# A change to a kernel

A Trainium2 kernel in raw Bass. Each change is traced through the code before it is run; then its result is given, and at the end why.

## The inputs

From the reference program:

~~~python
D_MODEL = 1024
BATCH = 1
SEQ = 256
DEPTH = 2
N_MEM = 256
CONV_WIDTH = D_MODEL
CONV_KERNEL = 31
DIFF_HEADS = 8
DIFF_HEAD_DIM = D_MODEL // DIFF_HEADS // 2
ATTN_WIDTH = DIFF_HEADS * 2 * DIFF_HEAD_DIM
IN_COLS = 2 * CONV_WIDTH + 3 * ATTN_WIDTH + 2 * D_MODEL
Q_BLOCK = 128
ROPE_THETA = 10000.0
X_HEADS = 4
X_HEAD_DIM = D_MODEL // X_HEADS
N_GROUPS = 4
EXPERTS_PER_GROUP = 8
N_EXPERTS = N_GROUPS * EXPERTS_PER_GROUP
TOP_K = 2
EXPERT_FF = D_MODEL // 2
MOE_BLOCK = 128
RMS_EPS = 1e-6
LN_EPS = 1e-5
kernel_name = 'hybrid_conformer_diffattn_hmoe_encoder'
_drawn_inputs = setup_inputs
def setup_inputs(seed: int = 0) -> dict:
    key = jax.random.key(seed)
    ks = iter(jax.random.split(key, 40))
    def w(shape, fan_in):
        return jax.random.normal(next(ks), shape, jnp.float32) * (fan_in ** -0.5)
    def gain(shape):
        return 1.0 + 0.02 * jax.random.normal(next(ks), shape, jnp.float32)
    def small(shape, s):
        return s * jax.random.normal(next(ks), shape, jnp.float32)
    L, D = DEPTH, D_MODEL
    return {
        'x': jax.random.normal(next(ks), (BATCH, SEQ, D), jnp.float32),
        'mem': jax.random.normal(next(ks), (BATCH, N_MEM, D), jnp.float32),
        'positions': jnp.broadcast_to(jnp.arange(SEQ, dtype=jnp.int32), (BATCH, SEQ)),
        'norm_mix_g': gain((L, D)),
        'w_in': w((L, D, IN_COLS), D),
        'conv_dw': w((L, CONV_KERNEL, CONV_WIDTH), CONV_KERNEL),
        'conv_db': small((L, CONV_WIDTH), 0.02),
        'conv_ln_g': gain((L, CONV_WIDTH)),
        'conv_ln_b': small((L, CONV_WIDTH), 0.02),
        'w_conv_out': w((L, CONV_WIDTH, D), CONV_WIDTH),
        'lam_q1': small((L, DIFF_HEAD_DIM), 0.1),
        'lam_k1': small((L, DIFF_HEAD_DIM), 0.1),
        'lam_q2': small((L, DIFF_HEAD_DIM), 0.1),
        'lam_k2': small((L, DIFF_HEAD_DIM), 0.1),
        'subln_g': gain((L, 2 * DIFF_HEAD_DIM)),
        'w_attn_out': w((L, ATTN_WIDTH, D), ATTN_WIDTH),
        'w_out': w((L, D, D), D),
        'norm_mem_g': gain((L, D)),
        'norm_x_g': gain((L, D)),
        'w_xq': w((L, D, D), D),
        'w_xkv': w((L, D, 2 * D), D),
        'w_xo': w((L, D, D), D),
        'norm_ffn_g': gain((L, D)),
        'w_group': w((L, D, N_GROUPS), D),
        'b_group': small((L, N_GROUPS), 0.01),
        'w_router': w((L, D, N_EXPERTS), D),
        'b_router': small((L, N_EXPERTS), 0.01),
        'w1': w((L, N_EXPERTS, D, EXPERT_FF), D),
        'w3': w((L, N_EXPERTS, D, EXPERT_FF), D),
        'w2': w((L, N_EXPERTS, EXPERT_FF, D), EXPERT_FF),
        'final_norm_g': gain((D,)),
    }
def setup_inputs(seed=0):
    import zlib
    import numpy as np
    out = dict(_drawn_inputs(seed))
    spreads = {}
    factors = {'norm_x_g': 5.616, 'b_group': 3.303, 'final_norm_g': 2.925}
    for name, (base, spread) in spreads.items():
        noise = np.random.default_rng([zlib.crc32(name.encode()), seed]).standard_normal(out[name].shape)
        drawn = base * np.exp(spread * noise) if base else spread * noise
        out[name] = __import__('jax').numpy.asarray(drawn.astype(out[name].dtype))
    for name, factor in factors.items():
        out[name] = (out[name] * factor).astype(out[name].dtype)
    return out
~~~

## The kernel

This version passes the check below. Parts that the changes do not touch are left out, as marked.

~~~python
import math
from contextlib import ExitStack
import numpy as np
import concourse.bass as bass
from concourse import mybir
P = 128
F32 = mybir.dt.float32
F32R = mybir.dt.float32r
I32 = mybir.dt.int32
ALU = mybir.AluOpType
ACT = mybir.ActivationFunctionType
AX = mybir.AxisListType
LAYERS = 2
T = 256
TT = T // P
D = 1024
DC = D // P
# ... lines 18 to 25 left out
FF = D // 2
FC = FF // P
SLAB = 512
RING = 6
PAIRS = EXPERTS // 2
CAP = 32
MAX_PASSES = T // CAP
HALVES = D // SLAB
# ... lines 34 to 42 left out
C_ID = 0
C_TRI = C_ID + P
C_MEAN = C_TRI + P
C_IOTA = C_MEAN + P
C_THR = C_IOTA + CAP
# ... lines 48 to 56 stand in the diff
PROD = 3 * TURNS // 2
C_FWD = C_OML + LAYERS
C_INV = C_FWD + 3 * 2 * PROD
C_TAPS = C_INV + 2 * P
NCON = C_TAPS + 2 * PROD
RMS_EPS = 1e-6
# ... lines 63 to 68 left out
TURN_SLOTS = 9
EXTRA_SLOT = 9
FIRST_PAIRS = [(6, 7, 4, 8, 3, 2), (0, 1, 5, EXTRA_SLOT, 6, 7)]
PAIR_SLOTS = [(5, 6, 7, 4, 8, 2), (3, 0, 1, 5, 6, 7), (4, 8, 2, 3, 0, 1)]
KINDS = len(PAIR_SLOTS)
# ... lines 74 to 79 stand in the diff
SPLITS = 4
NQ = QUARTERS * len(SLABS)
BANKS = 8
VALUE_BANK = 6
MIX_BANK = 7
# ... lines 85 to 98 left out
def banks_of_jobs():
    where, used, at = {}, [0] * BANKS, [-1] * BANKS
    for n, job in enumerate(JOBS):
# ... lines 102 to 113 left out
        b = min(banks, key=lambda x: at[x])
        at[b] = n
# ... lines 116 to 121 left out
def last_quarters():
    at = {}
# ... lines 124 to 137 left out
class Chain:
    def __init__(self, eng, sem):
        self.eng, self.sem, self.n = eng, sem, 0
    def note(self, ins):
        ins.then_inc(self.sem, 1)
        self.n += 1
        return self.n
    def after(self, n):
        self.eng.wait_ge(self.sem, n)
    def link(self, ins):
        self.after(self.note(ins))
def constants():
# ... lines 150 to 152 left out
    c[:, C_SIGN] = np.where(p % (2 * HALF) < HALF, -1.0, 1.0)
    c[:, C_TRI:C_TRI + P] = (p[:, None] < p[None, :]) / D
    c[:, C_MEAN:C_MEAN + P] = 1.0 / D
# ... lines 156 to 170 left out
    for k in range(KERN):
        re, im = np.cos(angle * k), -np.sin(angle * k)
        c[k, C_TAPS:C_TAPS + 2 * PROD] = np.concatenate([re, im - re, re + im])
    c[:, C_IOTA:C_IOTA + CAP] = np.arange(CAP)
    c[:, C_THR:C_THR + MAX_PASSES - 1] = CAP * np.arange(1, MAX_PASSES)
# ... lines 176 to 183 stand in the diff
    return c
def encoder(nc, consts, x, mem, positions, norm_mix_g, w_in, conv_dw, conv_db, conv_ln_g, conv_ln_b, w_conv_out,
            lam_q1, lam_k1, lam_q2, lam_k2, subln_g, w_attn_out, w_out, norm_mem_g, norm_x_g, w_xq, w_xkv, w_xo,
            norm_ffn_g, w_group, b_group, w_router, b_router, w1, w3, w2, final_norm_g, out):
    with ExitStack() as ctx:
        def sb(name, shape, dt=F32):
            return ctx.enter_context(nc.sbuf_tensor(name, shape, dt))
        def sem(name):
            return ctx.enter_context(nc.semaphore(name))
        ring = sb("ring", [P, RING, DC * SLAB])
        ring_at = nc.sbuf_base - RING * DC * SLAB * 4
        h_u = sb("h_u", [P, 2, TT * D])
        h = h_u[:, 0, :].rearrange("p (s d) -> p s d", s=TT)
        uT = h_u[:, 1, :].rearrange("p (c t) -> p c t", c=DC)
        big = sb("big", [P, 7, DC * T])
        big_at = nc.sbuf_base - 7 * DC * T * 4
        memT = sb("memT", [P, DC, T])
        cst = sb("cst", [P, NCON])
        pk = sb("pk", [P, LAYERS, NPK])
        cur = sb("cur", [P, NPK])
        rope_cs = sb("rope_cs", [P, 2, T])
        work = sb("work", [P, 2304])
        small = sb("small", [P, 224])
# ... lines 207 to 213 stand in the diff
        wsplit = nc.alloc_sbuf_tensor_at("weight_split", [P, SPLITS, 2, DC * P], F32R,
                                         offset=ring_at + LAND * DC * SLAB * 4).ap()
        xsplit = nc.alloc_sbuf_tensor_at("operand_split", [P, 4, DC, T], F32R,
                                         offset=ring_at + LAND * DC * SLAB * 4 + SPLITS * quarter_bytes).ap()
        conv_hi = nc.alloc_sbuf_tensor_at("conv_high", [P, DC, T], F32R, offset=big_at + operand_bytes).ap()
        conv_lo = nc.alloc_sbuf_tensor_at("conv_low", [P, DC, T], F32R, offset=big_at + 3 * operand_bytes).ap()
        assert LAND * DC * SLAB * 4 + SPLITS * quarter_bytes + 4 * operand_bytes <= RING * DC * SLAB * 4
# ... lines 221 to 230 left out
        taps_in = big[0:KERN, 4, 0:D]
        taps_f = rows(6)
        fwd = [[cst[:, C_FWD + m * 2 * PROD:C_FWD + (m + 1) * 2 * PROD] for m in ms] for ms in ((0, 1), (2, 0))]
        inv = (cst[0:PROD + 1, C_INV:C_INV + P], cst[0:PROD, C_INV + P:C_INV + 2 * P])
        taps_m = cst[0:KERN, C_TAPS:C_TAPS + 2 * PROD]
# ... lines 236 to 246 left out
        uN = rows(6)
        memN = rows(3)
        ident = cst[:, C_ID:C_ID + P]
        tri = cst[:, C_TRI:C_TRI + P]
        mean_m = cst[:, C_MEAN:C_MEAN + P]
        iota = cst[:, C_IOTA:C_IOTA + CAP]
# ... lines 253 to 277 left out
        ss = small[:, 82:84]
# ... lines 279 to 290 left out
        def rt(*shape):
            n = int(np.prod(shape))
            a = rbuf[:, roff[0]:roff[0] + n]
            roff[0] += n
            if len(shape) == 1:
                return a
            names = "abcd"[:len(shape)]
            return a.rearrange(f"p ({' '.join(names)}) -> p {' '.join(names)}",
                               **{k: s for k, s in zip(names[:-1], shape[:-1])})
        logit = rt(TT, NR)
        m_g = rt(TT)
        d_g = rt(TT, GROUPS)
        e_g = rt(TT, GROUPS)
        g_w = rt(TT)
        eq_g = rt(TT, GROUPS)
        oh_g = rt(TT, GROUPS)
        mx_g = rt(TT)
        masked = rt(TT, EXPERTS)
        top1 = rt(TT)
        top2 = rt(TT)
        first = rt(TT, EXPERTS)
        mx_e = rt(TT)
        oh1 = rt(TT, EXPERTS)
        oh2 = rt(TT, EXPERTS)
        gap = rt(TT)
        e_gap = rt(TT)
        w_1 = rt(TT)
        w_2 = rt(TT)
        tok_w = rt(TT, EXPERTS)
        tok_w2 = rt(TT, EXPERTS)
        picked = rt(TT, EXPERTS)
        rank = rt(TT, EXPERTS)
        rbuf = work[:, 1024:2304]
        roff[0] = 0
        sel = rt(TT, 2, CAP)
        spread = rt(TT, 2, 2, CAP)
        xe = rt(DC, 2 * CAP)
        up_t = rt(FC, 2, CAP)
# ... lines 329 to 335 stand in the diff
        down_in = [sem(f"down_slabs_landed_kind_{t}") for t in range(KINDS)]
        first_up_in = [sem(f"up_slabs_landed_pair_{n}") for n in range(2)]
        first_down_in, second_down_in = sem("down_slabs_landed_pair_0"), [sem(f"down_halves_{k}_landed_pair_1") for k in range(2)]
        last_up_in = [sem(f"last_up_halves_{k}_landed") for k in range(2)]
        last_down_in = [sem(f"last_down_halves_{k}_landed") for k in range(2)]
        mixer_done = sem("mixer_buffers_free")
        slab_in = [sem(f"dense_slab_landed_{i}") for i in range(LAND)]
        freed = sem("expert_slots_freed")
        ident_in, cst_in, x_in, par_in, pos_in, mem_in, lam_in, sub_in, router_in = (sem(n) for n in (
            "identity_in", "consts_in", "x_in", "params_in", "pos_in", "mem_in", "lambdas_in", "subln_in", "router_params_in"))
        st_rows, st_pk, st_mss, st_mvar, st_msq, st_mn, st_mt, st_mg = (sem("setup_" + n) for n in (
            "rows_turned", "rows_kept", "mem_squares", "mem_variance", "mem_root", "mem_normed", "mem_turned",
            "mem_kept"))
        st_ang, st_cs, st_dot, st_exp, st_ch = (sem("setup_" + n) for n in (
# ... lines 350 to 363 stand in the diff
            each[made.num] = count
            return made
        unread = [sum(WHERE[j][0] == b for j in UNFREED) for b in range(BANKS)]
        full = [layered(USED[b], f"bank_full_{b}") for b in range(BANKS)]
        free = [layered(USED[b] - unread[b], f"bank_free_{b}") for b in range(BANKS)]
        dch, ach = sem("vector_chain"), sem("scalar_chain")
# ... lines 370 to 375 left out
        n_ss, n_var, n_root, n_inv, n_ready, n_turned, n_ready_act = (layered(c, "norm_" + n) for c, n in (
            (4 * TT, "squares"), (3, "variance"), (3, "root"), (3, "root_inverse"), (2, "first_rows_ready"),
# ... lines 378 to 399 left out
        def layer_counts(L):
            return lambda made, n: (made, L * each[made.num] + n)
        block = ctx.enter_context(nc.Block())
        def slab_source(name, L):
            kind, half = name[:-1], int(name[-1])
            c = {"a": 0, "g": D, "q": 2 * D, "k": 3 * D, "v": 4 * D, "gc": 5 * D, "ga": 6 * D}
# ... lines 406 to 415 left out
        def h_sum(s):
            return ps[:, 4 + 2 * s:6 + 2 * s, :].rearrange("p b n -> p (b n)")
# ... lines 418 to 441 left out
        def _(sp):
            sp.dma_start(cst[:, 0:P], consts[:, 0:P]).then_inc(ident_in, 16)
# ... lines 444 to 450 left out
            def up(L, i, j, at, landed):
                sp.dma_start(up_slot(at), up_source((w1, w3)[j % 2], L, 2 * i + j // 2)).then_inc(landed, 16)
            def up_half(L, i, j, at, k, landed):
                cs = slice(k * DC // 2, (k + 1) * DC // 2)
                sp.dma_start(up_slot(at)[:, cs, :],
                             up_source((w1, w3)[j % 2], L, 2 * i + j // 2)[:, cs, :]).then_inc(landed, 16)
            def down(L, i, e, at, landed):
                sp.dma_start(down_slot(at), down_source(L, 2 * i + e)).then_inc(landed, 16)
            def down_half(L, i, e, at, k, landed):
                fs = slice(k * FC // 2, (k + 1) * FC // 2)
                sp.dma_start(down_slot(at)[:, fs, :], down_source(L, 2 * i + e)[:, fs, :]).then_inc(landed, 16)
            def pair(L, i, kind, after_last=False):
                n = sp.snap(m)
                at = PAIR_SLOTS[kind]
# ... lines 465 to 481 left out
            def third_pair(L, i):
                n = sp.snap(m)
                at = PAIR_SLOTS[i]
# ... lines 485 to 494 left out
            def last_pair(L):
                n, i = sp.snap(m), PAIRS - 1
                at = PAIR_SLOTS[0]
# ... lines 498 to 510 left out
            def first_pairs(L, due):
# ... lines 512 to 528 left out
                n = sp.snap(m) + 2 if L else 0
# ... lines 530 to 535 left out
            for L in range(LAYERS):
                due = layer_counts(L)
                n_pair = sp.snap(m)
                for n, name in enumerate(SLABS):
# ... lines 540 to 547 left out
                    if L == 0 and n == 1:
                        sp.dma_start(cst[:, P:NCON], consts[:, P:NCON]).then_inc(cst_in, 16)
# ... lines 550 to 562 left out
                with sp.If(passes > 1):
                    with sp.Fori(1, passes) as _p:
                        for kind in range(KINDS):
                            pair(L, kind, kind, after_last=(kind == 0))
                        with sp.Fori(1, TRIPLES) as i:
                            for kind in range(KINDS):
                                pair(L, i * KINDS + kind, kind)
# ... lines 570 to 580 stand in the diff
            def attention_params():
                pool.dma_start(work[:, 0:T].bitcast(I32), positions[0].partition_broadcast(P)).then_inc(pos_in, 16)
                for j, lv in enumerate((lam_q1, lam_k1, lam_q2, lam_k2)):
                    for i in range(LAYERS):
                        pool.dma_start(work[:, 1024 + (i * 4 + j) * 64:1024 + (i * 4 + j + 1) * 64],
# ... lines 586 to 599 left out
            for L in range(LAYERS):
# ... lines 601 to 614 left out
                if L + 1 == LAYERS:
                    pool.wait_ge(*due(mem_lo, DC))
                    pool.dma_start(memT[:, 0:FC, :].rearrange("p c t -> p (c t)"),
                                   final_norm_g.partition_broadcast(P)).then_inc(fin_g, 16)
# ... lines 619 to 624 left out
            pool.wait_ge(fin_g, 16)
        @block.scalar
        def _(act):
# ... lines 628 to 638 left out
            act.activation(mss, mss, ACT.Sqrt).then_inc(st_msq, 1)
            def angles():
                act.wait_ge(st_ang, 1)
                act.activation(rope_cs[:, 0, :], wk(512, 2, T)[:, 0, :], ACT.Sin)
                act.activation(rope_cs[:, 1, :], wk(512, 2, T)[:, 1, :], ACT.Sin, scale=cst[:, C_SIGN:C_SIGN + 1]).then_inc(st_cs, 1)
# ... lines 644 to 655 left out
            for L in range(LAYERS):
                due = layer_counts(L)
                split = [0]
                def split_to(q):
                    for k in range(split[0], min(q, NQ)):
# ... lines 661 to 665 left out
                        act.activation(split_quarter(k, 0), landed_quarter(k), ACT.Copy).then_inc(w_hi, 1)
# ... lines 667 to 669 left out
                def squares(n):
                    for s in range(TT):
                        if n > 0:
                            act.wait_ge(*due(h_ready, 4 * (n - 1) + 3 + s))
                        act.activation(uN[:, s, :], h[:, s, :], ACT.Square,
                                       accum_out=ss[:, s:s + 1]).then_inc(n_ss, 1)
# ... lines 676 to 678 left out
                def root(n):
                    act.wait_ge(*due(n_var, n + 1))
                    act.activation(ss, ss, ACT.Sqrt).then_inc(n_root, 1)
                def scale_rows(n, tiles):
                    act.wait_ge(*due(n_inv, n + 1))
                    for s in tiles:
                        act.activation(uN[:, s, :], h[:, s, :], ACT.Copy,
                                       scale=ss[:, s:s + 1]).then_inc(n_ready_act, 1)
                def half_squares(half):
                    for s in range(TT):
                        act.wait_ge(*due(h_ready, 4 + 2 * half + s + 1))
                        act.activation(uN[:, s, half * SLAB:(half + 1) * SLAB], h[:, s, half * SLAB:(half + 1) * SLAB], ACT.Square,
                                       accum_out=half_ss[:, s, half:half + 1]).then_inc(n_ss, 1)
                def turned(kind, dst, row, j):
                        b = bank(f"{kind}{j}")
                        act.wait_ge(*due(full[b], turn(f"{kind}{j}")))
                        for c in range(2):
                            ins = act.activation(dst[:, 2 * j + c, :], ps[:, b, c * T:(c + 1) * T], ACT.Copy,
                                                 scale=par[:, 2 * j + c, row:row + 1])
# ... lines 698 to 701 left out
                def turned_high(kind, dst, row):
                    for j in range(4):
                        b = bank(f"{kind}{j}")
                        act.wait_ge(*due(full[b], turn(f"{kind}{j}")))
                        for c in range(2):
                            act.activation(dst[0][:, 2 * j + c, :], ps[:, b, c * T:(c + 1) * T], ACT.Copy,
                                           scale=par[:, 2 * j + c, row:row + 1]).then_inc(hi_ready, 1)
                def out(job, dst, ready, n, func=ACT.Copy, scale=1.0):
                    if job in LAST_QUARTER:
                        ahead(job)
                    evac(job, dst, func, scale).then_inc(ready, 1)
# ... lines 713 to 718 left out
                for c in range(DC):
                    if L == 0 and c % 2 == 0:
                        act.wait_ge(st_mg, c // 2 + 1)
                    act.activation(mem_s[0][:, c, :], memT[:, c, :], ACT.Copy, scale=mem_gain(L, c)).then_inc(mem_hi, 1)
# ... lines 723 to 728 left out
                else:
                    act.wait_ge(added[1], act.snap(u))
                    act.activation(uN[:, 1, :], h_sum(1), ACT.Square, accum_out=ss[:, 1:2]).then_inc(n_ss, 1)
                    act.wait_ge(row_taken, L)
                    act.activation(uN[:, 0, :], h[:, 0, :], ACT.Square, accum_out=ss[:, 0:1]).then_inc(n_ss, 1)
                    act.activation(h[:, 1, :], h_sum(1), ACT.Copy).then_inc(h_taken, 1)
# ... lines 735 to 743 left out
                for j in range(4):
# ... lines 745 to 747 left out
                    act.activation(taps_f[0:PROD, j // 2, (j % 2) * SLAB:(j % 2 + 1) * SLAB], ps[0:PROD, b, :],
                                   ACT.Copy).then_inc(taps_ready, 1)
# ... lines 750 to 774 left out
                for j in range(8):
# ... lines 776 to 780 left out
                    out(job, qraw[:, j % 2].rearrange("p c t -> p (c t)"), qraw_ready, j + 1,
                        scale=0.125 if j < 4 else 1.0)
# ... lines 783 to 786 left out
                    if job == "k.0":
                        act.wait_ge(*due(ln_var, 1))
                        act.activation(ln_rs, ln_rs, ACT.Sqrt).then_inc(ln_root, 1)
# ... lines 790 to 795 left out
                for s in range(ATTN_STEPS + 1):
# ... lines 797 to 805 left out
                    if s >= 1:
                        act.wait_ge(*due(at_full, s))
                        act.activation(aTs[:, (s - 1) % 2, :], ps[:, MIX_BANK, 0:T], ACT.Copy).then_inc(at_ready, 1)
                    if s >= 5 and s % 4 == 1 or s == ATTN_STEPS:
# ... lines 810 to 814 left out
                        act.activation(o_all[:, 4 * g:4 * g + 4, :].rearrange("p s e -> p (s e)"), ps[:, VALUE_BANK, :],
                                       ACT.Copy).then_inc(o_ready, 1)
# ... lines 817 to 819 left out
                act.activation(ssq, ssq, ACT.Sqrt).then_inc(o_root, 1)
                out("xk.2", xkT[:, 4:6, :], xk_ready, 3)
                for j in range(4):
                    act.wait_ge(*due(full[bank(f"oT{j}")], turn(f"oT{j}")))
                    act.activation(o_s[0][:, 2 * j:2 * j + 2, :], ps[:, bank(f"oT{j}"), :].rearrange("p (c t) -> p c t", c=2),
                                   ACT.Copy, scale=sub_col).then_inc(hi_ready, 1)
# ... lines 826 to 834 left out
                act.activation(conv_s[0], conv, ACT.Copy).then_inc(conv_hi_ready, 1)
# ... lines 836 to 841 left out
                for j in range(2, 4):
                    out(f"xv.{j}", xv[:, j % 2, SLAB:2 * SLAB], xv_ready, j + 1)
# ... lines 844 to 848 left out
                def xturn(hd):
                    act.wait_ge(*due(xt_full, hd + 1))
                    act.activation(pT[:, hd % 2, :], ps[:, 6 + hd % 2, :], ACT.Copy).then_inc(xt_ready, 1)
                def xq_out(j):
                    out(f"xq.{j}", xqT[:, 2 * j:2 * j + 2, :].rearrange("p c t -> p (c t)"), xq_ready, j + 1,
                        scale=1.0 / 16)
# ... lines 855 to 873 left out
                root(2)
                act.wait_ge(*due(n_inv, 3))
                for s in range(TT):
                    act.activation(uN[:, s, :].rearrange("t (c p) -> t p c", c=DC),
                                   h[:, s, :].rearrange("t (p c) -> t p c", c=DC), ACT.Copy,
                                   scale=ss[:, s:s + 1]).then_inc(n_ready_act, 1)
                act.wait_ge(*due(r_diff, 1))
                act.activation(e_g, d_g, ACT.Exp).then_inc(r_exp, 1)
                act.wait_ge(*due(r_gap, 1))
                act.activation(e_gap, gap, ACT.Exp).then_inc(r_gexp, 1)
                act.wait_ge(*due(rank_ready, 1))
# ... lines 885 to 893 stand in the diff
                        act.wait_ge(added[s], n)
                    scatter_columns(n)
                def hidden():
                    n = act.snap(u)
                    act.wait_ge(up_done, n + 1)
                    act.activation(up_sb.rearrange("t (c p) -> t p c", c=FC), ps[:, 1, :].rearrange("t (p c) -> t p c", c=FC),
                                   ACT.Copy).then_inc(up_out, 1)
                    act.wait_ge(upt_done, n + 1)
                    a4 = ps[:, 2, :].rearrange("p (f e w s) -> p f e w s", f=FC, e=2, w=2)
                    act.activation(silu_t, a4[:, :, :, 0, :], ACT.Silu).then_inc(silu_ready, 1)
                    act.reg_add(u, u, 1)
                scatter_columns(act.snap(u))
# ... lines 906 to 909 left out
                with act.If(passes > 1):
# ... lines 911 to 914 left out
                    act.nop()
                act.nop()
            act.activation(spare, cst[:, C_ID:C_ID + 1], ACT.Sqrt)
            for s in range(TT):
# ... lines 919 to 926 stand in the diff
            dve.wait_ge(st_mss, TT)
            dve.tensor_scalar(mss, mss, 1.0 / D, RMS_EPS, ALU.mult, ALU.add).then_inc(st_mvar, 1)
            dve.wait_ge(st_msq, 1)
            sc.link(dve.reciprocal(mss, mss))
            dve.wait_ge(ident_in, 16)
            for s in range(TT):
                dve.tensor_scalar(mem_diag[:, s, :], ident, mss[:, s:s + 1], None, ALU.mult).then_inc(st_mn, 1)
# ... lines 934 to 941 left out
            def rope_angles():
# ... lines 943 to 947 left out
                sc.link(dve.tensor_scalar(ang, posf, cst[:, C_INVF:C_INVF + 1], None, ALU.mult))
                kk = wk(1536, 2, T)
                sc.link(dve.tensor_scalar(kk[:, 1, :], ang, 1.0 / (2 * math.pi), 0.0, ALU.mult, ALU.add))
                sc.link(dve.tensor_scalar(kk[:, 0, :], ang, 1.0 / (2 * math.pi), 0.25, ALU.mult, ALU.add))
                sc.link(dve.tensor_scalar(kk, kk, MAGIC, None, ALU.add))
                sc.link(dve.tensor_scalar(kk, kk, MAGIC, None, ALU.subtract))
                prev = ang.unsqueeze(1).to_broadcast([P, 2, T])
                for part in TWO_PI:
                    sc.link(dve.scalar_tensor_tensor(red, kk, -part, prev, ALU.mult, ALU.add))
                    prev = red
                sc.link(dve.tensor_scalar(red[:, 0, :], red[:, 0, :], math.pi / 2, None, ALU.add))
                ins = dve.tensor_scalar(red, red, SIN_MAX, -SIN_MAX, ALU.min, ALU.max)
                ins.then_inc(st_ang, 1)
            def lambda_dots():
# ... lines 962 to 966 left out
                dve.tensor_reduce(small[:, 104:108], lp, AX.X, ALU.add).then_inc(st_dot, 1)
# ... lines 968 to 981 left out
            for L in range(LAYERS):
# ... lines 983 to 996 left out
                def variance(n):
# ... lines 998 to 1000 left out
                    dve.tensor_scalar(ss, ss, 1.0 / D, RMS_EPS, ALU.mult, ALU.add).then_inc(n_var, 1)
                def inverse(n):
                    dve.wait_ge(*due(n_root, n + 1))
                    dve.reciprocal(ss, ss).then_inc(n_inv, 1)
                    dve.wait_ge(*due(n_inv, n + 1))
                def norm(n):
                    variance(n)
                    inverse(n)
                    dve.tensor_scalar(uN[:, 0, :], h[:, 0, :], ss[:, 0:1], None, ALU.mult).then_inc(n_ready, 1)
# ... lines 1010 to 1014 left out
                def low(job, dst, c, n, have, scale, ready):
                    hi, lo = (d[:, c:c + n, :] for d in dst)
                    at = c % 2
# ... lines 1018 to 1036 left out
                if L > 0:
                    dve.wait_ge(added[0], dve.snap(u))
                    dve.tensor_copy(h[:, 0, :], h_sum(0)).then_inc(row_taken, 1)
# ... lines 1040 to 1049 left out
                def gated(j):
                    job, s, half = f"a.{j}", j % 2, j // 2
# ... lines 1052 to 1058 left out
                def products(half):
                    for b in range(TT):
                        for r in range(2):
# ... lines 1062 to 1065 left out
                            cols = slice(half * SLAB, (half + 1) * SLAB)
                            dve.tensor_tensor(prods[r][0:PROD, b, cols], ps[0:PROD, bank(job), :], taps_f[0:PROD, r, cols],
                                              ALU.mult).then_inc(free[bank(job)], 1)
                def row_stats():
# ... lines 1070 to 1077 left out
                    dve.tensor_scalar(ln_rs, ln_mv[:, :, 1], LN_EPS, None, ALU.add).then_inc(ln_var, 1)
# ... lines 1079 to 1100 left out
                for j in range(8):
# ... lines 1102 to 1109 left out
                    dve.tensor_tensor(dst, qraw[:, j % 2], qswap[:, j % 2], ALU.add).then_inc(rope_ready, 1)
# ... lines 1111 to 1127 left out
                for s in range(ATTN_STEPS):
# ... lines 1129 to 1140 left out
                    dve.scalar_tensor_tensor(amix[:, s % 2, :], E[:, s % 2, 0, :], rc[:, 0:1], etmp, ALU.mult,
                                             ALU.add).then_inc(a_ready, 1)
# ... lines 1143 to 1152 left out
                dve.tensor_scalar(ssq, ssq, 1.0 / P, LN_EPS, ALU.mult, ALU.add).then_inc(o_var, 1)
# ... lines 1154 to 1179 left out
                for j in range(4):
# ... lines 1181 to 1188 left out
                    dve.tensor_tensor(hi, m, g, ALU.add).then_inc(m_hi, 1)
# ... lines 1190 to 1192 left out
                def add_to_h(kind, base, jobs=range(4)):
                    for j in jobs:
                        job, s, half = f"{kind}{j}", j % 2, j // 2
# ... lines 1196 to 1198 left out
                        dve.tensor_tensor(hs, hs, ps[:, bank(job), :], ALU.add).then_inc(h_ready, 1)
# ... lines 1200 to 1265 left out
                ch.link(dve.tensor_scalar(oh_g, oh_g, -1.0, 1e30, ALU.add, ALU.mult))
                for s in range(TT):
                    ch.link(dve.tensor_tensor(masked[:, s, :].rearrange("p (g e) -> p g e", g=GROUPS),
                                              logit[:, s, GROUPS:NR].rearrange("p (g e) -> p g e", g=GROUPS),
                                              oh_g[:, s, :].unsqueeze(2).to_broadcast([P, GROUPS, PER_GROUP]), ALU.add))
                for top, oh in ((top1, oh1), (top2, oh2)):
# ... lines 1272 to 1276 left out
                    if oh is oh1:
                        ch.link(dve.scalar_tensor_tensor(masked, oh1, -3e30, masked, ALU.mult, ALU.add))
                dve.tensor_tensor(picked, oh1, oh2, ALU.add).then_inc(r_mask, 1)
                dve.tensor_tensor(gap, top2, top1, ALU.subtract).then_inc(r_gap, 1)
                dve.wait_ge(*due(r_exp, 1))
                ch.link(dve.tensor_reduce(g_w, e_g, AX.X, ALU.add))
                ch.link(dve.reciprocal(g_w, g_w))
                dve.wait_ge(*due(r_gexp, 1))
                ch.link(dve.tensor_scalar(w_1, e_gap, 1.0, None, ALU.add))
                ch.link(dve.reciprocal(w_1, w_1))
# ... lines 1287 to 1290 left out
                ch.link(dve.tensor_scalar(rank, rkb[:, 0:TT * EXPERTS].rearrange("p (s e) -> p s e", s=TT), float(D), 1.0,
                                          ALU.mult, ALU.add))
                ch.link(dve.tensor_tensor(rank, rank, picked, ALU.mult))
                ch.link(dve.tensor_scalar(rank, rank, -1.0, None, ALU.add))
                def two(tokens, i):
                    return tokens[:, :, 2 * i:2 * i + 2] if isinstance(i, int) else tokens[:, :, bass.ds(i * 2, 2)]
                def pair_select(n, i):
# ... lines 1298 to 1300 left out
                    dve.tensor_tensor(sel, two(rank, i).unsqueeze(3).to_broadcast([P, TT, 2, CAP]),
                                      iota.unsqueeze(1).unsqueeze(1).to_broadcast([P, TT, 2, CAP]),
                                      ALU.is_equal).then_inc(sel_ready, 1)
                def pair_spread(n, i, again=True):
                    dve.wait_ge(sel_ready, n + 1)
# ... lines 1306 to 1312 stand in the diff
                    dve.wait_ge(xg_done, n + 1)
                    dve.tensor_tensor(xe, ps[:, 0, :].rearrange("p (c s) -> p c s", c=DC),
                                      expert_gain.unsqueeze(2).to_broadcast([P, DC, 2 * CAP]),
                                      ALU.mult).then_inc(xe_ready, 1)
                def pair_tail(n, more=True):
                    dve.wait_ge(silu_ready, n + 1)
                    a4 = ps[:, 2, :].rearrange("p (f e w s) -> p f e w s", f=FC, e=2, w=2)
                    dve.tensor_tensor(up_t, silu_t, a4[:, :, :, 1, :], ALU.mult).then_inc(upt_ready, 1)
                    if more:
                        pair_tokens(n + 1)
                    dve.wait_ge(y_done, n + 1)
                    dve.tensor_copy(y_sb, ps[:, 3, :]).then_inc(y_out, 1)
                    dve.reg_add(u, u, 1)
                def pair_two_on(i):
                    n = dve.snap(u)
                    pair_tail(n)
# ... lines 1329 to 1333 left out
                ch.link(dve.tensor_tensor(tok_w, tok_w, tok_w2, ALU.add))
                dve.wait_ge(*due(full[bank("counts")], turn("counts")))
                ch.link(dve.tensor_reduce(cnt1, ps[:, bank("counts"), 0:EXPERTS], AX.X, ALU.max))
                pair_spread(dve.snap(u), 0, again=False)
                ch.link(dve.tensor_scalar(cnt1, cnt1, float(D), None, ALU.mult))
                ch.link(dve.tensor_tensor(thr7, cst[:, C_THR:C_THR + MAX_PASSES - 1],
                                          cnt1.to_broadcast([P, MAX_PASSES - 1]), ALU.is_lt))
                ch.link(dve.tensor_reduce(cnt1, thr7, AX.X, ALU.add))
                dve.tensor_scalar(npass_i[:], cnt1, 1.0, None, ALU.add).then_inc(rank_ready, 1)
# ... lines 1343 to 1345 left out
                    pair_select(n, i)
                    pair_spread(n, i)
                pair_tokens(dve.snap(u))
                pair_ahead(dve.snap(u) + 1, 1)
# ... lines 1350 to 1359 stand in the diff
                        pair_ahead(dve.snap(u), 0)
                        pair_tokens(dve.snap(u))
                        pair_ahead(dve.snap(u) + 1, 1)
# ... lines 1363 to 1383 stand in the diff
            pe.wait_ge(ident_in, 16)
            for _ in range(12):
                pe.matmul(ps[:, 0, 0:P], ident, ident, start=True, stop=True)
            pe.wait_ge(par_in, 16 * 6)
            for i in range(LAYERS):
                for c in range(DC):
                    last = pe.transpose(ps[:, 7, i * K_WR + c * ROWS:i * K_WR + (c + 1) * ROWS], prow[0:ROWS, i, c * P:(c + 1) * P],
                                        ident[0:ROWS, 0:ROWS])
            last.then_inc(st_rows, 1)
            def turn_rows(dst, src, j):
                for c in range(2):
                    for s in range(TT):
                        last = pe.transpose(dst[:, c * T + s * P:c * T + (s + 1) * P],
                                            src[:, s, (2 * j + c) * P:(2 * j + c + 1) * P], ident)
# ... lines 1398 to 1412 left out
            for L in range(LAYERS):
# ... lines 1414 to 1424 left out
                def used(last, job, more=()):
# ... lines 1426 to 1517 left out
                def forward(half):
                    for b in range(TT):
                        for r in range(2):
                            job = f"f.{half}{2 * b + r}"
                            dst = begin(job)
                            pe.wait_ge(*due(glu_ready, 2 * half + 2))
# ... lines 1524 to 1527 left out
                def backward(half):
                    for b in range(TT):
                        job = f"y.{2 * half + b}"
                        dst = begin(job)
                        for r in range(2):
                            pe.wait_ge(*due(free[bank(f"f.{half}{2 * b + r}")], turn(f"f.{half}{2 * b + r}")))
# ... lines 1534 to 1712 left out
                for s in range(TT):
                    for half in range(HALVES):
                        pe.matmul(ps[:, 4 + 2 * s + half, :], ident, h[:, s, half * SLAB:(half + 1) * SLAB],
                                  start=True, stop=True)
                def again(count, idle):
                    for _ in range(count):
                        pe.matmul(ps[:, idle, :], ident, cst[:, 0:SLAB], start=True, stop=True)
                again(2, bank("nf3"))
# ... lines 1721 to 1729 left out
                def gather(n, part):
                    if part == 0:
                        pe.wait_ge(sel_ready, n + 1)
                    for c in range(part * DC // 2, (part + 1) * DC // 2):
                        for s in range(TT):
                            last = pe.matmul(ps[:, 0, c * 2 * CAP:(c + 1) * 2 * CAP], uN[:, s, c * P:(c + 1) * P],
                                             sel[:, s].rearrange("p e s -> p (e s)"), start=(s == 0), stop=(s == TT - 1))
                    if part == 1:
                        last.then_inc(xg_done, 1)
                def turn_spread(n):
# ... lines 1740 to 1754 stand in the diff
                        for j in range(4):
                            e = j // 2
                            last = pe.matmul(ps[CAP * j:CAP * (j + 1), 1, :], xe[:, k, e * CAP:(e + 1) * CAP],
                                             up_slot(slots[j])[:, k, :], start=(k == 0), stop=(k == DC - 1),
                                             skip_group_check=True)
                        if k == DC // 2 - 1:
                            last.then_inc(up_half, 1)
                        if k == DC // 2:
                            pe.wait_ge(up_half, n + 1)
                            pe.sem_inc(freed, UP_HALF)
                    last.then_inc(up_done, 1)
                    pe.wait_ge(up_done, n + 1)
                    pe.sem_inc(freed, UPS - UP_HALF)
                def turn_up(n):
                    pe.wait_ge(up_out, n + 1)
                    pe.wait_ge(scat_ready, n + 1)
                    for f in range(FC):
                        last = pe.transpose(ps[:, 2, f * P:(f + 1) * P], up_sb[:, f * P:(f + 1) * P], ident)
                    last.then_inc(upt_done, 1)
                def down_product(n, slots, landed):
                    pe.wait_ge(upt_ready, n + 1)
                    for f in range(FC):
                        if f % 2 == 0:
# ... lines 1778 to 1784 stand in the diff
                    pe.wait_ge(y_done, n + 1)
                    pe.sem_inc(freed, PER_PAIR - UPS)
                def scatter(n):
# ... lines 1788 to 1805 stand in the diff
                    scatter(n)
                def kind_pair(kind):
                    c = pe.snap(rounds[kind])
                    pair(PAIR_SLOTS[kind], [(up_in[kind], c * 64 + 64)] * 2, [(down_in[kind], c * 32 + 32)] * 2)
                    pe.reg_add(rounds[kind], rounds[kind], 1)
                def last_pair():
                    c = pe.snap(ends)
                    pair(PAIR_SLOTS[0], [(last_up_in[k], c * 64 + 64) for k in range(2)],
                         [(last_down_in[k], c * 32 + 32) for k in range(2)], more=False)
                    pe.reg_add(ends, ends, 1)
                again(1, bank("router1"))
# ... lines 1817 to 1826 left out
                with pe.If(passes > 1):
# ... lines 1828 to 1833 left out
                    pe.nop()
# ... lines 1835 to 1838 left out
def kernel(**inputs):
# ... lines 1840 to 1847 left out
    o = nc.dram_tensor("out_0_dram", (1, T, D), F32, kind="ExternalOutput").ap()
# ... lines 1849 to 1851 left out
~~~

## The check

Each version is built for the chip and then run in the instruction-level simulator with its race detector on. The run must end, and the outputs must be finite and agree with the reference within bounds. A version can fail by a data race, a semaphore race, a deadlock, NaN or inf, wrong values, a read of memory that it has not written, or a refusal by the build. The simulator fills memory that was never written with NaN and refuses most reads of bytes that still belong to an earlier tile. The race detector takes semaphore waits and drains, with what follows from them, as order. Queue order serves between TensorE's matmuls and transposes, except in the row-tile case below; on another engine it does not order a compute instruction's write after an earlier compute instruction's read, whatever the distance. It also counts as data races, when nothing orders them, two engines on one PSUM bank and 32-partition quadrant, reads included; two matmuls from different row tiles of one tiling mode into one bank and quadrant; and two Pool instructions in which different Q7 cores both read or both write the same 16 partitions, the cores being counted from each operand's start partition. A wait on an engine's compute instruction covers its earlier compute instructions. Most reads of SBUF or PSUM bytes last written under another tensor's name are refused, padding included.

## Change 1, to the kernel above

~~~diff
--- before.py
+++ after.py
@@ -48,9 +48,7 @@
 C_DESC = C_THR + MAX_PASSES - 1
 C_INVF = C_DESC + EXPERTS
 C_SIGN = C_INVF + 1
-C_MLO = C_SIGN + 1
-C_MHI = C_MLO + 1
-C_LAM = C_MHI + 1
+C_LAM = C_SIGN + 1
 C_OML = C_LAM + LAYERS
 TURNS = 80
 PERIOD = 2 * TURNS
@@ -74,6 +72,7 @@
 TRIPLES = PAIRS // KINDS
 UP_HALF = 4
 UPS = 2 * UP_HALF
+WARM_UP = 5
 PER_PAIR = UPS + 4
 LAND = 2
 QUARTERS = 4
@@ -176,8 +175,6 @@
     c[:, C_DESC:C_DESC + EXPERTS] = EXPERTS - np.arange(EXPERTS)
     step = np.float32(-math.log(10000.0))
     c[:, C_INVF] = np.exp(step * (p % HALF).astype(np.float32) / np.float32(HALF))
-    c[:, C_MLO] = (p // CAP) % 2 == 0
-    c[:, C_MHI] = (p // CAP) % 2 == 1
     for i in range(LAYERS):
         c[:, C_LAM + i] = 0.8 - 0.6 * math.exp(-0.3 * i)
         c[:, C_OML + i] = 1.0 - (0.8 - 0.6 * math.exp(-0.3 * i))
@@ -207,7 +204,7 @@
         mem_diag = work[:, 2048 - TT * P:2048].rearrange("p (s t) -> p s t", s=TT)
         npass_i = sb("npass_i", [P, 1], I32)
         sqo = sb("sqo", [P, ATTN_STEPS // 4, P])
-        tail = sb("tail", [P, 2 * T + SLAB + FC * 2 * CAP])
+        tail = sb("tail", [P, T + SLAB + FC * 2 * CAP])
         ps = ctx.enter_context(nc.psum_tensor("ps", [P, 8, SLAB], F32))
         quarter_bytes = 2 * DC * P * 4
         operand_bytes = DC * T * 4
@@ -329,7 +326,7 @@
         y_sb = sqo[:].rearrange("p g e -> p (g e)")
         rbuf = tail
         roff[0] = 0
-        scat = rt(2, T)
+        scat = rt(T)
         up_sb = rt(SLAB)
         silu_t = rt(FC, 2, CAP)
         up_in = [sem(f"up_slabs_landed_kind_{t}") for t in range(KINDS)]
@@ -350,14 +347,15 @@
             "angles", "sincos", "lambda_dots", "lambda_exps", "vector_chain"))
         taps_landed = sem("conv_taps_landed")
         row_taken, h_taken = sem("layer_first_rows_taken"), sem("layer_other_rows_taken")
+        fin_rows = sem("final_rows_with_gain")
         np_ready, np_seen = sem("passes_ready"), sem("passes_seen")
         sel_ready, spread_ready, xg_done, gt_done, xe_ready, scat_ready, up_half, up_done, up_out, upt_done, silu_ready, \
             upt_ready, y_done, y_out = (sem("moe_" + n) for n in (
                 "select_ready", "spread_ready", "gathered", "spread_turned", "tokens_ready", "scatter_ready",
                 "up_first_half", "up_done", "up_out", "up_turned", "silu_ready", "hidden_ready", "down_done", "down_out"))
         added = [sem(f"moe_added_{s}") for s in range(TT)]
-        fin_g, fin_ss, fin_var, fin_sq, fin_ch, fin_out, out_done = (sem("final_" + n) for n in (
-            "gain_in", "squares", "variance", "root", "chain", "rows_ready", "stored"))
+        fin_g, fin_ss, fin_var, fin_sq, fin_ch, fin_out, fin_out_act, out_done = (sem("final_" + n) for n in (
+            "gain_in", "squares", "variance", "root", "chain", "rows_ready", "rows_ready_act", "stored"))
         each = {}
         def layered(count, name):
             made = sem(name)
@@ -570,11 +568,10 @@
                         last_pair(L)
                     sp.nop()
                 sp.nop()
-            for s in range(TT):
-                for half in range(HALVES):
-                    cols = slice(half * SLAB, (half + 1) * SLAB)
-                    sp.wait_ge(fin_out, HALVES * s + half + 1)
-                    sp.dma_start(out[0, s * P:(s + 1) * P, cols], uN[:, s, cols]).then_inc(out_done, 16)
+            for s, half, made, n in ((0, 0, fin_out, 1), (1, 0, fin_out_act, 1), (0, 1, fin_out, 2), (1, 1, fin_out, 3)):
+                cols = slice(half * SLAB, (half + 1) * SLAB)
+                sp.wait_ge(made, n)
+                sp.dma_start(out[0, s * P:(s + 1) * P, cols], uN[:, s, cols]).then_inc(out_done, 16)
             sp.wait_ge(out_done, 16 * TT * HALVES)
         @block.gpsimd
         def _(pool):
@@ -885,9 +882,7 @@
                 passes = act.value_load(npass_i[0:1, 0:1], min_val=1, max_val=MAX_PASSES)
                 def scatter_columns(n):
                     act.wait_ge(gt_done, n + 1)
-                    act.activation(scat[:, 0, :], ps[:, 2, 0:T], ACT.Copy, scale=cst[:, C_MLO:C_MLO + 1])
-                    act.activation(scat[:, 1, :], ps[:, 2, 0:T], ACT.Copy,
-                                   scale=cst[:, C_MHI:C_MHI + 1]).then_inc(scat_ready, 1)
+                    act.activation(scat, ps[:, 2, 0:T], ACT.Copy).then_inc(scat_ready, 1)
                 def next_scatter_columns():
                     n = act.snap(u)
                     for s in range(TT):
@@ -919,8 +914,11 @@
                 act.wait_ge(added[s], act.snap(u))
                 act.activation(uT[:, s * FC:(s + 1) * FC, :].rearrange("p c t -> p (c t)"), h_sum(s), ACT.Square,
                                accum_out=ss[:, s:s + 1]).then_inc(fin_ss, 1)
-                act.wait_ge(fin_var, s + 1)
-                act.activation(ss[:, s:s + 1], ss[:, s:s + 1], ACT.Sqrt).then_inc(fin_sq, 1)
+            act.wait_ge(fin_var, 1)
+            act.activation(ss, ss, ACT.Sqrt).then_inc(fin_sq, 1)
+            act.wait_ge(fin_rows, TT * HALVES)
+            act.wait_ge(fin_ch, 1)
+            act.activation(uN[:, 1, 0:SLAB], uN[:, 1, 0:SLAB], ACT.Copy, scale=ss[:, 1:2]).then_inc(fin_out_act, 1)
         @block.vector
         def _(dve):
             sc = Chain(dve, st_ch)
@@ -1306,7 +1304,7 @@
                     if again:
                         dve.wait_ge(gt_done, n)
                     for dup in range(2):
-                        dve.tensor_tensor(spread[:, :, :, dup, :], sel,
+                        dve.tensor_tensor(spread[:, :, dup, :, :], sel,
                                           two(tok_w, i).unsqueeze(3).to_broadcast([P, TT, 2, CAP]),
                                           ALU.mult).then_inc(spread_ready, 1)
                 def pair_tokens(n):
@@ -1350,10 +1348,10 @@
                 with dve.Fori(0, PAIRS - 2) as i:
                     pair_two_on(i)
                 pair_tail(dve.snap(u))
-                pair_tail(dve.snap(u), more=False)
                 passes = dve.value_load(npass_i[0:1, 0:1], min_val=1, max_val=MAX_PASSES)
                 with dve.If(passes > 1):
                     with dve.Fori(1, passes) as _p:
+                        pair_tail(dve.snap(u), more=False)
                         dve.drain()
                         dve.tensor_scalar(rank, rank, -float(CAP), None, ALU.add)
                         dve.drain()
@@ -1363,21 +1361,24 @@
                         with dve.Fori(0, PAIRS - 2) as i:
                             pair_two_on(i)
                         pair_tail(dve.snap(u))
-                        pair_tail(dve.snap(u), more=False)
                     dve.nop()
-                dve.nop()
-            fc = Chain(dve, fin_ch)
+                pair_tail(dve.snap(u), more=False)
+            fc, fg = Chain(dve, fin_ch), Chain(dve, fin_rows)
             dve.wait_ge(fin_g, 16)
             gain = memT[:, 0:FC, :].rearrange("p c t -> p (c t)")
             for s in range(TT):
-                dve.wait_ge(fin_ss, s + 1)
-                dve.tensor_scalar(ss[:, s:s + 1], ss[:, s:s + 1], 1.0 / D, RMS_EPS, ALU.mult, ALU.add).then_inc(fin_var, 1)
-                dve.wait_ge(fin_sq, s + 1)
-                fc.link(dve.reciprocal(ss[:, s:s + 1], ss[:, s:s + 1]))
+                dve.wait_ge(added[s], dve.snap(u))
                 for half in range(HALVES):
                     cols = slice(half * SLAB, (half + 1) * SLAB)
-                    dve.scalar_tensor_tensor(uN[:, s, cols], h_sum(s)[:, cols], ss[:, s:s + 1], gain[:, cols], ALU.mult,
-                                             ALU.mult).then_inc(fin_out, 1)
+                    n = fg.note(dve.tensor_tensor(uN[:, s, cols], h_sum(s)[:, cols], gain[:, cols], ALU.mult))
+            dve.wait_ge(fin_ss, TT)
+            dve.tensor_scalar(ss, ss, 1.0 / D, RMS_EPS, ALU.mult, ALU.add).then_inc(fin_var, 1)
+            fg.after(n)
+            dve.wait_ge(fin_sq, 1)
+            fc.link(dve.reciprocal(ss, ss))
+            for s, half in ((0, 0), (0, 1), (1, 1)):
+                cols = slice(half * SLAB, (half + 1) * SLAB)
+                dve.tensor_scalar(uN[:, s, cols], uN[:, s, cols], ss[:, s:s + 1], None, ALU.mult).then_inc(fin_out, 1)
         @block.tensor
         def _(pe):
             prow = big[:, 0, :].rearrange("p (l d) -> p l d", l=LAYERS)
@@ -1740,15 +1741,17 @@
                     pe.wait_ge(spread_ready, n * 2 + 2)
                     for s in range(TT):
                         last = pe.transpose(ps[:, 2, s * P:(s + 1) * P],
-                                            spread[:, s].rearrange("p e w s -> p (e w s)"), ident)
+                                            spread[:, s].rearrange("p w e s -> p (w e s)"), ident)
                     last.then_inc(gt_done, 1)
                 def first_tokens():
                     n = pe.snap(u)
                     gather(n, 0)
                     gather(n, 1)
                     turn_spread(n)
-                def up_product(n, slots, landed):
+                def up_product(n, slots, landed, more):
                     pe.wait_ge(xe_ready, n + 1)
+                    if not more:
+                        again(WARM_UP, 0)
                     for k in range(DC):
                         if k % (DC // 2) == 0:
                             pe.wait_ge(*landed[k // (DC // 2)])
@@ -1778,7 +1781,8 @@
                             pe.wait_ge(*landed[f // 2])
                         for j in range(4):
                             e, half = j // 2, j % 2
-                            last = pe.matmul(ps[CAP * j:CAP * (j + 1), 3, :], up_t[:, f, e, :],
+                            g = 2 * half + e
+                            last = pe.matmul(ps[CAP * g:CAP * (g + 1), 3, :], up_t[:, f, e, :],
                                              down_slot(slots[4 + e])[:, f, half * SLAB:(half + 1) * SLAB], start=(f == 0),
                                              stop=(f == FC - 1), skip_group_check=True)
                     last.then_inc(y_done, 1)
@@ -1788,18 +1792,23 @@
                     pe.wait_ge(y_out, n + 1)
                     for s in range(TT):
                         for half in range(HALVES):
-                            last = pe.matmul(ps[:, 4 + 2 * s + half, :], scat[:, half, s * P:(s + 1) * P], y_sb,
+                            at = slice(2 * CAP * half, 2 * CAP * (half + 1))
+                            last = pe.matmul(ps[:, 4 + 2 * s + half, :], scat[at, s * P:(s + 1) * P], y_sb[at, :],
                                              start=False, stop=True, skip_group_check=True)
                         last.then_inc(added[s], 1)
                     pe.reg_add(u, u, 1)
                 def pair(slots, ups, downs, more=True):
                     n = pe.snap(u)
-                    up_product(n, slots, ups)
+                    up_product(n, slots, ups, more)
                     if more:
                         gather(n + 1, 0)
+                    else:
+                        again(1, 0)
                     turn_up(n)
                     if more:
                         gather(n + 1, 1)
+                    else:
+                        again(1, 0)
                     down_product(n, slots, downs)
                     if more:
                         turn_spread(n + 1)
~~~

### Trace

1. Hunks, in the diff's order.
- Constants: `C_MLO` and `C_MHI` go, `C_LAM` and all later columns move down by two. `WARM_UP = 5` is added.
- `constants()`: the two mask columns go.
- `tail`: T = 256 fewer columns; `scat` becomes `rt(T)`.
- Semaphores: `fin_rows` and `fin_out_act` are added.
- SP: the four output stores take a new order and new waits.
- ACT: `scatter_columns` is one copy of bank 2. The final part takes one Sqrt for both `ss` columns and scales one half row of `uN`.
- DVE: `spread` changes its index order. The last `pair_tail(more=False)` moves behind the branch. The final part multiplies `h_sum` by the gain first.
- PE: `turn_spread` order, warm-up matmuls into bank 0, the partition order of `down_product` in bank 3, and K = 64 matmuls in `scatter` into banks 4 to 7.

2. Constants. `C_LAM = C_SIGN + 1`, and `C_OML`, `C_FWD`, `C_INV`, `C_TAPS` and `NCON` are derived from it. `constants()` fills by name, so host and chip move together. The printed uses of the masks are all removed. No disagreement appears.

3. `tail` now holds T + SLAB + FC*2*CAP = 256 + 512 + 256 = 1024 columns. `scat` takes 256, `up_sb` 512 and `silu_t` 4*2*32 = 256. The sum is exact, and space shrinks.

4. Does the new partition order agree in all three places? `spread` is `rt(TT, 2, 2, CAP)`. `spread[:, :, dup, :, :]` has shape [P, 2, 2, 32], like `sel`. After `"p w e s -> p (w e s)"` the transposed row is 64*dup + 32*e + slot.
`down_product` writes row CAP*g with `g = 2 * half + e`, which is 64*half + 32*e + slot. For j = 0, 1, 2, 3 this gives g = 0, 2, 1, 3, so all four column tiles are covered once.
`scatter` takes rows 0-63 for half 0 and 64-127 for half 1, from `scat` and `y_sb` alike. Half 0 of y meets the dup 0 copy of the weights, and half 1 meets dup 1. The masks are therefore not needed, and the values agree.

5. Do the 64-row tiles in `scatter` clash? For s = 0 the row tile at 0 writes bank 4 and the one at 64 writes bank 5; for s = 1 they write banks 6 and 7. Each bank keeps one row tile on every trip. The seeding `pe.matmul(ps[:, 4 + 2 * s + half, :], ident, ...)` uses all 128 rows, another tiling mode, and it leaves the written bits set over all four quadrants, so `start=False` adds. Operands start at partitions 0 and 64, which the Trainium skill's TensorE page allows as row positions. `last.then_inc(added[s], 1)` sits on the later matmul, and a wait on it covers the earlier one. Closed.

6. Who else holds bank 0 at the warm-up? `again(WARM_UP, 0)` comes after `pe.wait_ge(xe_ready, n + 1)`, and `xe_ready` is raised by the DVE instruction that reads bank 0. With `more` false no gather for n + 1 has written it. The two `again(1, 0)` calls follow on the same engine. They read `ident` and `cst[:, 0:SLAB]`, already used by `again(2, ...)`. Closed for the printed lines.

7. The moved `pair_tail`. With one pass: `pair_tail` with more, the load of `passes`, the branch skipped, then the last tail. With two passes: the tail of pass 1 runs at the loop's start, ahead of the drain and the change of `rank`; pass 2 runs, and its last tail follows the branch. `u` advances the same number of times. Is the load of `npass_i` ordered after its write? ACT waits on `rank_ready` before its own load, and DVE has since waited on `silu_ready`, which ACT raises later. Ordered.

8. Semaphore values at the end. `added[s]` gets one increment per pair and `u` counts pairs, so both engines wait for the full total. `fin_ss` reaches 2 from ACT. DVE waits `fin_ss >= 2` and raises `fin_var` to 1; ACT takes the root and raises `fin_sq`; DVE inverts and raises `fin_ch`. ACT waits `fin_rows >= 4`, and `fg.note` gives four increments. No cycle is found.

9. The stores: (0,0) on `fin_out` 1, (1,0) on `fin_out_act` 1, (0,1) on `fin_out` 2, (1,1) on `fin_out` 3. The DVE order is (0,0), (0,1), (1,1), so each store waits for its own half. ACT's half `uN[:, 1, 0:SLAB]` is read after `fin_rows` 4 and `fin_ch` 1. Closed.

10. Who reads banks 4 to 7 in the final part? ACT, for s = 0: `act.wait_ge(added[s], act.snap(u))`, then a Square over `h_sum(s)`, banks 4 and 5, all partitions. DVE, for s = 0: `dve.wait_ge(fin_g, 16)`, then `dve.wait_ge(added[s], dve.snap(u))`, then `dve.tensor_tensor(uN[:, s, cols], h_sum(s)[:, cols], gain[:, cols], ALU.mult)`, bank 4 and then bank 5.
Does anything put one after the other? The removed code had `dve.wait_ge(fin_ss, s + 1)` before DVE touched `h_sum(s)`, which put its read after ACT's Square. The new `dve.wait_ge(fin_ss, TT)` stands after all four products. On ACT's side `fin_rows` is awaited only after both Squares. `fin_g` comes from a DMA and does not depend on ACT's Square.

11. Could earlier waits order them? DVE's last waits in `pair_tail` are on `silu_ready` and `y_done`. ACT raises `silu_ready` before the last scatter, and the Squares follow it in ACT's program, so that covers none of them. Both engines are released by the same increment of `added[0]`. For s = 1 the pattern repeats on banks 6 and 7.

12. Do two reads count? The Trainium skill's PSUM page says that a ScalarE read and a VectorE read of one bank and quadrant raise `PSUM_COLLISION`, reads against reads included. The check counts it as a race too. Within layers the code keeps to this: ACT takes `h_sum(1)` at a layer's start while DVE copies `h_sum(0)`.

13. Weighing. The slot order, row tiles, warm-up and moved tail all close. The final gain products read banks 4 to 7 with no order against ACT's Squares of the same banks. The two are unordered on every schedule, and nothing found earlier stops the run. The forecast is a data race on a PSUM bank, met first at bank 4.

Verdict before the run: it fails with a data race (chance of passing: 4 in 100).

### Result

The version failed with a data race.

~~~text
PsumBankConflict: PSUM bank conflict (core 0): Activation READ(ps) and the earlier DVE READ(ps) both use PSUM bank 4, partitions 0-31, and nothing orders them: the earlier instruction is DVE instruction #1013 and engine Activation is only synchronized with DVE instructions through #1012.
Prior Instruction I-4965 : DVE TensorTensor wait:S[moe_added_0]>=R[DVE_DVE_dve_unit_snap_4962] out=[dt.float32@big_set+12288:[[14336, 128], [1, 512]]] in=[dt.float32@ps_set+2048:[[4096, 128], [1, 512]], dt.float32@memT_set:[[2048, 128], [1, 512]]] op=AluOpType.mult  update:S[final_rows_with_gain]++1
Current Instruction I-2609 : ACT Activation wait:S[moe_added_0]>=R[Activation_Activation_act_unit_snap_2606] out=[dt.float32@h_u_set+2048:[[4096, 128], [1, 1024]], dt.float32@small_set+82:[[224, 128], [1, 1]]] in=[dt.float32@ps_set+2048:[[4096, 128], [1, 1024]], 0, 1, 0] func=ActivationFunctionType.Square  update:S[final_squares]++1
~~~

## Trying a fix

Step 10 found it: Activation's Square I-2609 and DVE's gain product I-4965 (#1013) both read bank 4 on `moe_added_0` alone. `fin_ss` must be awaited before each s's products; that restores the removed order and also covers banks 6 and 7.

~~~diff
--- before.py
+++ after.py
@@ -1368,5 +1368,5 @@
             gain = memT[:, 0:FC, :].rearrange("p c t -> p (c t)")
             for s in range(TT):
-                dve.wait_ge(added[s], dve.snap(u))
+                dve.wait_ge(fin_ss, s + 1)
                 for half in range(HALVES):
                     cols = slice(half * SLAB, (half + 1) * SLAB)
~~~

ACT raises `fin_ss` to s + 1 after its Square of `h_sum(s)`, and that Square waited for `added[s]`. DVE's products thus follow both the Square and the scatter. ACT needs nothing from DVE between its two Squares, so no cycle arises; the second increment follows the first on one engine. The later wait for TT stays. The risk is a hidden fault in the reordered scaling or stores, whose waits recount correctly. Chance of passing: 91 in 100.

The patched version passed the check.

The run confirms that the pair on banks 4 to 7 is now ordered and that nothing behind it fails; the patched version was not run on a chip. The patch cures the fault. It gives up the overlap of a Square with the gain products of the same `h_sum(s)`, which is the fault itself; the rest of the change stays. The code shows another place, which was not run: in place of the patch's wait, and with the wait on `added[s]` kept on DVE, ACT could await `fin_rows` at `HALVES * (s + 1)` before each Square. With both waits the two engines would wait for each other.

## Why change 1 failed

The rule is that two engines on one PSUM bank and 32-partition quadrant must be ordered, reads included. The check applies it and the Trainium skill's PSUM page states it. Before the change `dve.wait_ge(fin_ss, s + 1)` stood ahead of DVE's reads of `h_sum(s)`. On a chip overlapping reads would be harmed too: by that page colliding readers mostly get wrong data and the run ends with status 1004.

The trace in hindsight. The forecast was right. Steps 10 to 12 decided it, and they hold.

Step 6 rests partly on left-out lines, as it says.

The patched version keeps the new slot order, the 64-row matmuls, the warm-up and the moved `pair_tail`, so as far as the simulator can tell steps 4 to 7 are settled for the path that the run took. Whether it took more than one pass is not shown, so the two-pass part of step 7 rests on the reading. It also keeps the single root, the gain products, ACT's half row and the reordered stores, so the pass covers steps 8 and 9 as well, except that DVE now waits on `fin_ss` instead of `added[s]` before each row's products.

To carry over. When a change moves a PSUM access ahead of a wait on another engine's semaphore, check whether that wait also kept the two engines' accesses to the same bank and 32-partition quadrant apart; read against read counts.
